# Gated-delta layer: head-major DRAM layout for the cumulative gate rows, and an earlier, separate load of each head's decay matrix

A Trainium2 kernel in Tile, reviewed for correctness before it was run.

## The reference

~~~python
import math
import jax, jax.numpy as jnp
from jax import lax
import numpy as np
D_MODEL = 1024
BATCH = 1
SEQ = 1024
DEPTH = 2
N_A_LAYERS = DEPTH // 2
N_B_LAYERS = DEPTH - N_A_LAYERS
EPS = 1e-6
A_HEADS = 8
A_DK = 128
A_DV = 256
A_QK_W = A_HEADS * A_DK
A_V_W = A_HEADS * A_DV
A_CONV_CH = 2 * A_QK_W + A_V_W
A_IN_W = A_CONV_CH + A_V_W + 2 * A_HEADS
CONV_W = 4
CHUNK = 64
B_Q_HEADS = 32
B_KV_HEADS = 4
B_GROUP = B_Q_HEADS // B_KV_HEADS
B_HD = 64
B_W = B_Q_HEADS * B_HD
B_KV_W = B_KV_HEADS * B_HD
WINDOW = 128
BLOCK = 128
N_BUCKETS = 32
MAX_DIST = 128
kernel_name = "yoco_gated_deltanet_swa_sink_hybrid"
def rms_norm(x, g):
    xf = x.astype(jnp.float32)
    y = xf * lax.rsqrt(jnp.mean(xf * xf, axis=-1, keepdims=True) + EPS)
    return (y * g.astype(jnp.float32)).astype(x.dtype)
def l2_norm(x):
    xf = x.astype(jnp.float32)
    return xf * lax.rsqrt(jnp.sum(xf * xf, axis=-1, keepdims=True) + EPS)
def causal_depthwise_conv(x, w):
    c = x.shape[-1]
    return lax.conv_general_dilated(
        x, w[:, None, :].astype(x.dtype), window_strides=(1,),
        padding=[(CONV_W - 1, 0)], dimension_numbers=("NWC", "WIO", "NWC"),
        feature_group_count=c)
def chunk_gated_delta_rule(q, k, v, g, beta):
    B, T, H, _ = q.shape
    N = T // CHUNK
    def chunks(t):
        return t.reshape(B, N, CHUNK, H, -1).transpose(0, 1, 3, 2, 4)
    q, k, v = chunks(q), chunks(k), chunks(v)
    g = jnp.cumsum(g.reshape(B, N, CHUNK, H).transpose(0, 1, 3, 2), axis=-1)
    beta = beta.reshape(B, N, CHUNK, H).transpose(0, 1, 3, 2)
    tri = jnp.tril(jnp.ones((CHUNK, CHUNK), dtype=bool))
    strict = jnp.tril(jnp.ones((CHUNK, CHUNK), dtype=bool), -1)
    decay = jnp.exp(jnp.where(tri, g[..., :, None] - g[..., None, :], -jnp.inf))
    kk = jnp.einsum("bnhcd,bnhsd->bnhcs", k, k)
    lower = jnp.where(strict, beta[..., :, None] * kk * decay, 0.0)
    rhs = jnp.concatenate([v * beta[..., None], k * (beta * jnp.exp(g))[..., None]], axis=-1)
    sol = lax.linalg.triangular_solve(lower, rhs, left_side=True, lower=True, unit_diagonal=True)
    u, w = sol[..., :A_DV], sol[..., A_DV:]
    qk = jnp.einsum("bnhcd,bnhsd->bnhcs", q, k) * decay
    q_dec = q * jnp.exp(g)[..., None]
    k_dec = k * jnp.exp(g[..., -1:] - g)[..., None]
    g_last = jnp.exp(g[..., -1])
    def step(S, inp):
        qk_i, qd_i, kd_i, u_i, w_i, gl_i = inp
        v_new = u_i - jnp.einsum("bhck,bhkv->bhcv", w_i, S)
        o = jnp.einsum("bhck,bhkv->bhcv", qd_i, S) + jnp.einsum("bhcs,bhsv->bhcv", qk_i, v_new)
        S = S * gl_i[..., None, None] + jnp.einsum("bhck,bhcv->bhkv", kd_i, v_new)
        return S, o
    xs = tuple(t.swapaxes(0, 1) for t in (qk, q_dec, k_dec, u, w, g_last))
    S0 = jnp.zeros((B, H, A_DK, A_DV), jnp.float32)
    _, o = lax.scan(step, S0, xs)
    return o.transpose(1, 0, 3, 2, 4).reshape(B, T, H, A_DV)
def gated_deltanet_mixer(h, w_in, conv_w, a_log, dt_bias, o_gain, w_out):
    B, T, _ = h.shape
    proj = h @ w_in
    qkv, z, ab = jnp.split(proj, [A_CONV_CH, A_CONV_CH + A_V_W], axis=-1)
    qkv = jax.nn.silu(causal_depthwise_conv(qkv, conv_w))
    q, k, v = jnp.split(qkv, [A_QK_W, 2 * A_QK_W], axis=-1)
    q = l2_norm(q.reshape(B, T, A_HEADS, A_DK)) * (A_DK ** -0.5)
    k = l2_norm(k.reshape(B, T, A_HEADS, A_DK))
    v = v.reshape(B, T, A_HEADS, A_DV).astype(jnp.float32)
    b_logit, a_logit = jnp.split(ab.astype(jnp.float32), 2, axis=-1)
    beta = jax.nn.sigmoid(b_logit)
    g = -jnp.exp(a_log.astype(jnp.float32)) * jax.nn.softplus(a_logit + dt_bias.astype(jnp.float32))
    o = chunk_gated_delta_rule(q, k, v, g, beta)
    o = rms_norm(o, o_gain) * jax.nn.silu(z.reshape(B, T, A_HEADS, A_DV).astype(jnp.float32))
    return o.reshape(B, T, A_V_W).astype(h.dtype) @ w_out
def shared_kv(x, kv_norm, w_kv, k_gain):
    B, T, _ = x.shape
    nb = T // BLOCK
    kv = rms_norm(x, kv_norm) @ w_kv
    k, v = jnp.split(kv, 2, axis=-1)
    k = rms_norm(k.reshape(B, T, B_KV_HEADS, B_HD), k_gain)
    v = v.reshape(B, T, B_KV_HEADS, B_HD)
    def band(t):
        tb = t.reshape(B, nb, BLOCK, B_KV_HEADS, B_HD)
        prev = jnp.concatenate([jnp.zeros_like(tb[:, :1]), tb[:, :-1]], axis=1)
        return jnp.concatenate([prev, tb], axis=2)
    return band(k), band(v)
def t5_causal_bucket(dist):
    n = np.maximum(dist, 0)
    max_exact = N_BUCKETS // 2
    large = max_exact + (np.log(np.maximum(n, 1) / max_exact) / np.log(MAX_DIST / max_exact)
                         * (N_BUCKETS - max_exact)).astype(np.int64)
    large = np.minimum(large, N_BUCKETS - 1)
    return np.where(n < max_exact, n, large).astype(np.int32)
def band_bias_and_mask(rel_bias, seq):
    nb = seq // BLOCK
    qi = np.arange(BLOCK)[:, None]
    s = np.arange(2 * BLOCK)[None, :]
    dist = qi + BLOCK - s
    in_window = (dist >= 0) & (dist < WINDOW)
    bias = rel_bias.astype(jnp.float32)[jnp.asarray(t5_causal_bucket(dist))]
    bias = bias.transpose(2, 0, 1).reshape(B_KV_HEADS, B_GROUP, BLOCK, 2 * BLOCK)
    key_pos = np.arange(nb)[:, None] * BLOCK - BLOCK + s
    mask = in_window[None] & (key_pos >= 0)[:, None, :]
    return bias, jnp.asarray(mask)
def swa_sink_mixer(h, w_in, q_gain, sinks, w_out, k_band, v_band, bias, mask):
    B, T, _ = h.shape
    nb = T // BLOCK
    q, z = jnp.split(h @ w_in, 2, axis=-1)
    q = rms_norm(q.reshape(B, T, B_Q_HEADS, B_HD), q_gain) * (B_HD ** -0.5)
    q = q.reshape(B, nb, BLOCK, B_KV_HEADS, B_GROUP, B_HD)
    logits = jnp.einsum("bnqkgd,bnskd->bnkgqs", q, k_band).astype(jnp.float32) + bias
    logits = jnp.where(mask[None, :, None, None], logits, -jnp.inf)
    sink = sinks.astype(jnp.float32).reshape(B_KV_HEADS, B_GROUP)[..., None, None]
    m = jnp.maximum(jnp.max(logits, axis=-1, keepdims=True), sink)
    p = jnp.exp(logits - m)
    probs = p / (jnp.sum(p, axis=-1, keepdims=True) + jnp.exp(sink - m))
    o = jnp.einsum("bnkgqs,bnskd->bnqkgd", probs.astype(v_band.dtype), v_band)
    o = o.reshape(B, T, B_W) * jax.nn.silu(z)
    return o @ w_out
def setup_inputs(seed: int = 0) -> dict:
    key = jax.random.key(seed)
    ks = jax.random.split(key, 20)
    f = jnp.float32
    D = D_MODEL
    nA, nB = N_A_LAYERS, N_B_LAYERS
    def nrm(k, shape, scale):
        return jax.random.normal(k, shape, f) * scale
    dt = jnp.exp(jax.random.uniform(ks[5], (nA, A_HEADS), f, math.log(1e-3), math.log(1e-1)))
    return {
        "x": nrm(ks[0], (BATCH, SEQ, D), 1.0),
        "a_norm": 1.0 + nrm(ks[1], (nA, D), 0.02),
        "a_w_in": nrm(ks[2], (nA, D, A_IN_W), D ** -0.5),
        "a_conv": nrm(ks[3], (nA, CONV_W, A_CONV_CH), CONV_W ** -0.5),
        "a_A_log": jnp.log(jax.random.uniform(ks[4], (nA, A_HEADS), f, 1.0, 16.0)),
        "a_dt_bias": dt + jnp.log(-jnp.expm1(-dt)),
        "a_o_gain": 1.0 + nrm(ks[6], (nA, A_DV), 0.02),
        "a_w_out": nrm(ks[7], (nA, A_V_W, D), A_V_W ** -0.5),
        "kv_norm": 1.0 + nrm(ks[8], (D,), 0.02),
        "w_kv": nrm(ks[9], (D, 2 * B_KV_W), D ** -0.5),
        "k_gain": 1.0 + nrm(ks[10], (B_HD,), 0.02),
        "rel_bias": nrm(ks[11], (N_BUCKETS, B_Q_HEADS), 0.5),
        "b_norm": 1.0 + nrm(ks[12], (nB, D), 0.02),
        "b_w_in": nrm(ks[13], (nB, D, 2 * B_W), D ** -0.5),
        "b_q_gain": 1.0 + nrm(ks[14], (nB, B_HD), 0.02),
        "b_sinks": nrm(ks[15], (nB, B_Q_HEADS), 0.5),
        "b_w_out": nrm(ks[16], (nB, B_W, D), B_W ** -0.5),
    }
def reference(x, a_norm, a_w_in, a_conv, a_A_log, a_dt_bias, a_o_gain, a_w_out,
              kv_norm, w_kv, k_gain, rel_bias,
              b_norm, b_w_in, b_q_gain, b_sinks, b_w_out):
    bias, mask = band_bias_and_mask(rel_bias, x.shape[1])
    k_band = v_band = None
    for layer in range(DEPTH):
        if layer < N_A_LAYERS:
            i = layer
            x = x + gated_deltanet_mixer(rms_norm(x, a_norm[i]), a_w_in[i], a_conv[i], a_A_log[i],
                                         a_dt_bias[i], a_o_gain[i], a_w_out[i])
            if layer == N_A_LAYERS - 1:
                k_band, v_band = shared_kv(x, kv_norm, w_kv, k_gain)
        else:
            j = layer - N_A_LAYERS
            x = x + swa_sink_mixer(rms_norm(x, b_norm[j]), b_w_in[j], b_q_gain[j], b_sinks[j],
                                   b_w_out[j], k_band, v_band, bias, mask)
    return x
_drawn_inputs = setup_inputs
def setup_inputs(seed=0):
    import zlib
    import numpy as np
    out = dict(_drawn_inputs(seed))
    spreads = {}
    factors = {'a_norm': 3.064,
     'a_o_gain': 5.371,
     'kv_norm': 8.0,
     'k_gain': 8.0,
     'b_norm': 8.0,
     'b_q_gain': 8.0,
     'b_sinks': 186.642}
    for name, (base, spread) in spreads.items():
        noise = np.random.default_rng([zlib.crc32(name.encode()), seed]).standard_normal(out[name].shape)
        drawn = base * np.exp(spread * noise) if base else spread * noise
        out[name] = __import__('jax').numpy.asarray(drawn.astype(out[name].dtype))
    for name, factor in factors.items():
        out[name] = (out[name] * factor).astype(out[name].dtype)
    return out
~~~

## The kernel before

This version passed the check below.

Parts that the change does not touch are left out, as marked.

~~~python
from contextlib import ExitStack
import numpy as np
import concourse.bass as bass
import concourse.tile as tile
from concourse import mybir
F32 = mybir.dt.float32
F32R = mybir.dt.float32r
I32 = mybir.dt.int32
BF16 = mybir.dt.bfloat16
F16 = mybir.dt.float16
AF = mybir.ActivationFunctionType
ALU = mybir.AluOpType
AX = mybir.AxisListType
PSUM = bass.MemoryType.PSUM
DRAM = bass.MemoryType.DRAM
P = 128
T = 1024
D = 1024
NB = T // P
KT = D // P
AH = 8
NEG = -1.0e30
EPS = 1e-6
WAIT = {"kq": 0.7, "mask": 4.05, "level": 1.37, "fix": 2.05, "merge": 1.04, "row": 0.99, "new": 1.02, "state": 0.86, "low": 0.23}
WAIT_SUM = 4 * WAIT["kq"] + 1 * WAIT["mask"] + 10 * WAIT["level"] + 3 * WAIT["fix"] + 3 * WAIT["merge"] + 7 * WAIT["row"] + 8 * WAIT["new"] + 7 * WAIT["state"] + 7 * WAIT["low"]
LEVELS = (1, 2, 4, 8, 16, 32)
C_ID = 0
C_TRI = 129
C_ID2 = 257
C_SAME = 321
C_GRP = C_SAME + P
C_MSK = C_GRP + 16
C_W = C_MSK + 64 * len(LEVELS)
C_UP = C_TRI - 1
# ... lines 35 to 52 left out
class Kernel:
    def __init__(self, tc, ins, out, stop=None):
        self.tc, self.nc, self.I, self.out, self.stop = tc, tc.nc, ins, out, stop
        self.tasks, self.clock = [], 0
        self.ogT = None
    def later(self, delay, fn):
        self.tasks.append((self.clock + delay, fn))
        self.tasks.sort(key=lambda t: t[0])
# ... lines 61 to 67 left out
    def interleave(self, front, back, share, ahead=100):
# ... lines 69 to 80 left out
        for _ in back:
            pass
    def f32(self, ap):
        return ap.bitcast(F32)
    def rsqrt(self, pool, x, shape, name):
        nc = self.nc
        y = pool.tile(shape, F32, name=name + "y")
        t = pool.tile(shape, F32, name=name + "t")
# ... lines 89 to 98 left out
    def weight(self, src, shape, gain=None):
# ... lines 100 to 104 left out
        raw = view(self.wraw.tile([P, 1024], F32, name="wraw"))
        nc.sync.dma_start(raw, src)
        hi = view(pool.tile([P, 1024], F32R, name="whi"))
        lo = view(pool.tile([P, 1024], F32R, name="wlo"))
# ... lines 109 to 138 left out
    def consts(self, ctx):
        nc, tc, I = self.nc, self.tc, self.I
        cp = ctx.enter_context(tc.tile_pool(name="const", bufs=1))
        self.cp = cp
        self.cst = cp.tile([P, C_MSK], F32, name="cst")
        nc.scalar.dma_start(self.cst, I["cst"][:, 0:C_MSK])
        self.ident = self.cst[:, C_ID:C_ID + P]
        self.identr = cp.tile([P, P], F32R, name="identr")
# ... lines 147 to 149 left out
        self.mskh = cp.tile([P, 64 * (1 + len(LEVELS))], F16, name="mskh")
        nc.vector.tensor_copy(self.mskh[:, 0:64], self.id2)
    def bcast_rows(self, ap, n):
        return bass.AP(tensor=ap.tensor, offset=ap.offset, ap=[[0, P], [1, n]])
    def norm_half(self, half, xs, gain_col, tiles, stage, junk=None, wide=False, first=0):
        nc, N = self.nc, len(xs)
        ss = stage.tile([P, 4], F32, name="nss", bufs=2)[:, 0:N]
        if junk is None:
            junk = [stage.tile([P, D], BF16, name="sq", bufs=1)]
# ... lines 159 to 176 left out
        def turn(k):
            ps = self.dps.tile([P, 512], F32, name=tiles[k % len(tiles)])[:, 0:N * P]
# ... lines 179 to 190 left out
    def hT_tiles(self, hp):
        return [(hp.tile([P, KT, 512], F32R, name=f"hh{i}"), hp.tile([P, KT, 512], F32R, name=f"hl{i}"))
                for i in range(2)]
    def layer_a(self):
        nc, tc, I = self.nc, self.tc, self.I
        with ExitStack() as ctx:
            self.up = ctx.enter_context(tc.tile_pool(name="up", bufs=2))
            self.mm = ctx.enter_context(tc.tile_pool(name="mm", bufs=2, space=PSUM))
            self.dps = ctx.enter_context(tc.tile_pool(name="dps", bufs=2, space=PSUM))
            sm = self.sm = ctx.enter_context(tc.tile_pool(name="sm", bufs=2))
            self.ga = ga = ctx.enter_context(tc.tile_pool(name="gates", bufs=1))
            self.dl = dl = ctx.enter_context(tc.tile_pool(name="dl", bufs=1))
            self.dls = [self.dl0, ctx.enter_context(tc.tile_pool(name="dl1", bufs=1))]
            xv = I["x"].rearrange("o (n p) d -> (o n) p d", p=P)
            late = self.late
            def load_x(half):
                pool = self.dls[half]
                a, b = pool.tile([P, 2, D], F32, name="kq"), pool.tile([P, 2, D], F32, name="vt")
# ... lines 209 to 216 left out
            junk = [dl.tile([P, D], F32, name=i) for i in ("qh", "ql")]
            small = dl.tile([P, D], F32, name="xt")
# ... lines 219 to 223 left out
            dtb = ga.tile([P, 8], F32, name="dtb")
            nc.scalar.dma_start(dtb, self.bcast_rows(I["a_dt_bias"], 8))
            nA = ga.tile([P, 8], F32, name="nA")
            nc.scalar.dma_start(nA, self.bcast_rows(I["a_A_log"], 8))
            abw = ga.tile([P, KT, 16], F32, name="abw")
            nc.scalar.dma_start(abw, self.win[:, :, 6144:6160])
            self.gcol = gcol = ga.tile([P, 10], F32, name="gcol")
# ... lines 231 to 234 left out
            ps = self.mm.tile([P, 512], F32, name="mm")
            nc.tensor.transpose(out=ps[:, 0:10], in_=rows2, identity=self.ident[0:10, 0:10])
            nc.scalar.copy(out=gcol, in_=ps[:, 0:10])
            self.cw = cw = ga.tile([P, 4, 32], F32, name="cw")
            ps = self.mm.tile([P, 512], F32, name="mm")
            nc.tensor.transpose(out=ps[:, 0:P], in_=rows, identity=self.ident)
            nc.scalar.copy(out=cw.rearrange("p t b -> p (t b)"), in_=ps[:, 0:P])
            h0 = self.head_blocks(0)
            for b in (0, 1):
                h0[b].w = self.ready.pop(0)
            for half in range(2):
                if half:
                    turns = self.norm_half(1, xs, lambda k: gcol[:, k:k + 1], ("tr", "kqp"), sm, junk)
                gens = [h0[b].half(half, 0 if half else 14, 1 if half else 2) for b in (0, 1)]
                for k in range(len(turns) + 2):
# ... lines 250 to 262 left out
            self.b_consts(dl.tile([P, D], F32, name="lt"))
            self.lh = ga.tile([P, NB, P], F16, name="lhd")
            nc.gpsimd.memset(self.lh, 0.0)
            for _ in self.chain([self.head_in(0, h0), self.head_z(0, self.nxt, (0,))]):
                pass
            for h in range(AH):
                cur = self.cur
                back = []
                if h + 1 < AH:
                    back.append(self.head_in(h + 1))
                if h not in late:
                    back.append(self.head_z(h, cur, (0, 1) if h else (1,)))
                if h + 1 == AH:
                    back += [self.head_z(i, None) for i in late]
                    self.first = self.og_tiles(self.dl0, "kq", "vt")
                    self.og_load(self.ogT, 0, 0, self.first, self.raws)
                blocks = (4 if h + 1 < AH else 2 * len(late) + 2) + (0 if h in late or h + 1 == AH else 2 if h else 1)
                spare = 0.99 if h in late else 6 if h + 1 == AH else 10
                share = (10.4 * blocks - spare) / WAIT_SUM
                self.interleave(self.head_delta(h, cur), self.chain(back), share)
                self.later(2, lambda h=h, c=cur: self.head_out(h, c, h in late))
            self.flush()
    @staticmethod
# ... lines 286 to 288 left out
    def gates(self, raw, dtb, nA):
        nc, ga, sm = self.nc, self.ga, self.sm
        wab = ga.tile([P, KT, 32], F32R, name="wab")
        nc.vector.tensor_copy(wab[:, :, 0:16], raw)
        nc.vector.tensor_tensor(out=wab[:, :, 16:32], in0=raw, in1=self.f32(wab[:, :, 0:16]), op=ALU.subtract)
        pt = self.dps.tile([P, NB, 32], F32, name="tr")
        for half in range(2):
            hh, hl = self.hT[half]
            ps = self.mm.tile([P, 512], F32, name="mm")
            for k in range(KT):
                nc.tensor.matmul(ps[0:32, :], wab[:, k, :], hh[:, k, :], start=(k == 0), stop=False)
                if half == 0 and k < 7:
                    self.tick()
            for k in range(KT):
                nc.tensor.matmul(ps[0:16, :], wab[:, k, 0:16], hl[:, k, :], start=False, stop=(k == KT - 1))
            abT = sm.tile([P, 512], F32, name="zs", bufs=4)
            nc.scalar.copy(out=abT[0:32, :], in_=ps[0:32, :])
            def tr(abT=abT, half=half):
                for c in range(4):
                    nc.tensor.transpose(out=pt[:, half * 4 + c, :], in_=abT[0:32, c * P:(c + 1) * P],
                                        identity=self.ident[0:32, 0:32])
            self.later(1, tr)
        self.later(1, lambda: self.gate_math(pt, dtb, nA))
    def gate_math(self, pt, dtb, nA):
        nc, ga = self.nc, self.ga
        sh = [P, NB, 8]
        ab2 = ga.tile([P, NB, 32], F32, name="ab2")
        nc.scalar.copy(out=ab2, in_=pt)
        ab = ga.tile([P, NB, 16], F32, name="ab")
        nc.vector.tensor_tensor(out=ab, in0=ab2[:, :, 0:16], in1=ab2[:, :, 16:32], op=ALU.add)
        u = ga.tile(sh, F32, name="gt_u")
        nc.vector.tensor_tensor(out=u, in0=ab[:, :, 8:16], in1=dtb.unsqueeze(1).broadcast_to(sh), op=ALU.add)
        v = ga.tile(sh, F32, name="gt_v")
        nc.vector.tensor_scalar(out=v, in0=u, scalar1=-1.0, scalar2=None, op0=ALU.mult)
        nc.vector.tensor_tensor(out=v, in0=u, in1=v, op=ALU.min)
        e = ga.tile(sh, F32, name="gt_e")
        nc.scalar.activation(out=e, in_=v, func=AF.Exp)
        s = ga.tile(sh, F32, name="gt_s")
        nc.vector.tensor_scalar(out=s, in0=e, scalar1=2.0, scalar2=None, op0=ALU.add)
        nc.vector.reciprocal(s, s)
        nc.vector.tensor_tensor(out=s, in0=s, in1=e, op=ALU.mult)
        s2 = ga.tile(sh, F32, name="gt_s2")
# ... lines 331 to 338 left out
        nc.vector.scalar_tensor_tensor(out=v, in0=u, scalar=0.0, in1=v, op0=ALU.max, op1=ALU.add)
        nc.scalar.activation(out=nA, in_=nA, func=AF.Exp)
        self.g = ga.tile(sh, F32, name="g")
        nc.vector.scalar_tensor_tensor(out=self.g, in0=v, scalar=-1.0, in1=nA.unsqueeze(1).broadcast_to(sh),
                                       op0=ALU.mult, op1=ALU.mult)
        eb = ga.tile(sh, F32, name="gt_b")
        nc.scalar.activation(out=eb, in_=ab[:, :, 0:8], func=AF.Exp, scale=-1.0)
        nc.vector.tensor_scalar(out=eb, in0=eb, scalar1=1.0, scalar2=None, op0=ALU.add)
        self.beta = ga.tile(sh, F32, name="beta")
        nc.vector.reciprocal(self.beta, eb)
        self.nbeta = ga.tile(sh, F32, name="nbeta")
        nc.vector.tensor_scalar(out=self.nbeta, in0=self.beta, scalar1=-1.0, scalar2=None, op0=ALU.mult)
        self.later(20, self.gate_sums)
    def gate_sums(self):
        nc, ga = self.nc, self.ga
        sh = [P, NB, 8]
        tri = self.cst[:, C_TRI:C_TRI + P]
        ps = self.dps.tile([P, 2, 64], F32, name="tr")
# ... lines 357 to 360 left out
        self.G = ga.tile(sh, F32, name="G")
        nc.scalar.copy(out=self.G.rearrange("p n h -> p (n h)"), in_=ps[:, 0, :])
        gl = ga.tile(sh, F32, name="gl")
        nc.scalar.copy(out=gl.rearrange("p n h -> p (n h)"), in_=ps[:, 1, :])
        self.later(2, self.gate_rows)
        self.egl = ga.tile(sh, F32, name="egl")
        nc.scalar.activation(out=self.egl, in_=gl, func=AF.Exp)
        self.kdec = ga.tile(sh, F32, name="kdec")
        nc.vector.tensor_tensor(out=gl, in0=gl, in1=self.G, op=ALU.subtract)
        nc.scalar.activation(out=self.kdec, in_=gl, func=AF.Exp)
        self.mG = ga.tile(sh, F32, name="mG")
        nc.vector.tensor_scalar(out=self.mG, in0=self.G, scalar1=-1.0, scalar2=None, op0=ALU.mult)
        self.neG = ga.tile(sh, F32, name="neG")
        self.eG = ga.tile(sh, F32, name="eG")
        nc.scalar.activation(out=self.eG, in_=self.G, func=AF.Exp)
        nc.vector.tensor_scalar(out=self.neG, in0=self.eG, scalar1=-1.0, scalar2=None, op0=ALU.mult)
    def gate_rows(self):
        nc = self.nc
        ps = self.dps.tile([P, 512], F32, name="tr")
        nc.tensor.transpose(out=ps[0:64, 0:P], in_=self.G.rearrange("p n h -> p (n h)"), identity=self.ident)
        rows = self.sm.tile([P, 512], F32, name="zs", bufs=4)
        nc.scalar.copy(out=rows[0:64, 0:P], in_=ps[0:64, 0:P])
        nc.sync.dma_start(self.gd, rows[0:64, 0:P])
    class ConvBlock:
        def __init__(self, K, blk, sink):
            self.K, self.blk, self.sink, self.prev, self.w = K, blk, sink, None, None
        def half(self, half, lag=0, parts=1):
            K, blk = self.K, self.blk
            nc, cw = K.nc, K.cw
            if self.w is None:
                self.w = K.take()
            ps = K.mm.tile([P, 512], F32, name="mm")
# ... lines 393 to 395 left out
            u = K.up.tile([P, 515], F32, name="u", bufs=3)
            if half == 0:
                nc.gpsimd.memset(u[:, 0:3], 0.0)
            else:
                nc.gpsimd.tensor_copy(u[:, 0:3], self.prev[:, 512:515])
            nc.scalar.copy(out=u[:, 3:515], in_=ps)
            self.prev = u
            def conv():
                acc = K.up.tile([P, 512], F32, name="acc")
                nc.gpsimd.tensor_scalar(out=acc, in0=u[:, 3:515], scalar1=cw[:, 3, blk:blk + 1], scalar2=1.0,
                                        op0=ALU.mult, op1=ALU.mult)
                for t in (2, 1, 0):
# ... lines 408 to 410 left out
            if lag:
                K.later(lag, conv)
            else:
                conv()
    def head_tiles(self, h):
        dl, sm = self.dls[h % 2], self.sm
        H = self.nxt
        H.kq = dl.tile([P, NB, 2, P], F32, name="kq")
        H.vt = dl.tile([P, NB, 256], F32, name="vt")
        H.kt = dl.tile([P, NB, P], F32, name="kt")
        H.dm = dl.tile([P, NB, P], F32, name="dm")
        H.ssk = sm.tile([P, NB], F32, name="ssk")
        H.ssq = sm.tile([P, NB], F32, name="ssq")
    def head_blocks(self, h):
# ... lines 425 to 427 left out
        H = self.nxt = H()
        LAG = 8
        def transposes(src):
            ps = dps.tile([P, 4, P], F32, name="tr")
# ... lines 432 to 434 left out
        def norms(src, dst, half):
            for c in range(4):
                junk = sm.tile([P, P], BF16, name="junk", bufs=1)
                nc.scalar.activation(out=junk, in_=src(c), func=AF.Square,
                                     accum_out=dst[:, half * 4 + c:half * 4 + c + 1])
        def q_sink(half, acc):
            hs = slice(half * 4, half * 4 + 4)
            def f():
                dst = H.kq[:, hs, 1, :]
                nc.scalar.activation(out=dst, in_=acc.rearrange("p (c t) -> p c t", c=4), func=AF.Silu)
                nc.scalar.activation(out=acc.rearrange("p (c t) -> p c t", c=4), in_=dst, func=AF.Square)
                sq = sm.tile([P, 16, 32], F32, name="sqT", bufs=1)
                nc.vector.transpose(out=sq.rearrange("p c d -> p (c d)"), in_=acc)
                part = sm.tile([P, 16], F32, name="part", bufs=2)
                nc.vector.tensor_reduce(out=part, in_=sq, op=ALU.add, axis=AX.X)
                def g():
                    ps = dps.tile([P, 512], F32, name="tr")[:, 0:16]
                    nc.tensor.matmul(ps, self.same, part, start=True, stop=True)
                    nc.vector.tensor_tensor(out=part, in0=ps, in1=self.group, op=ALU.mult)
                    nc.vector.tensor_reduce(out=H.ssq[:, half * 4:half * 4 + 4],
                                            in_=part.rearrange("p (n g) -> p n g", g=4), op=ALU.add, axis=AX.X)
                self.later(16, g)
            f()
        def k_sink(half, acc):
            def f():
                hs = slice(half * 4, half * 4 + 4)
                nc.scalar.activation(out=acc, in_=acc, func=AF.Silu)
                def g():
                    ps = transposes(lambda c: acc[:, c * P:(c + 1) * P])
                    nc.scalar.copy(out=H.kt[:, hs, :], in_=ps)
                    norms(lambda c: H.kt[:, half * 4 + c, :], H.ssk, half)
                    if half:
                        self.keys_normed(H)
                self.later(LAG, g)
            f()
        def v_sink(vb):
            def s(half, acc):
                nc.scalar.activation(out=acc, in_=acc, func=AF.Silu)
                def g():
                    ps = transposes(lambda c: acc[:, c * P:(c + 1) * P])
                    nc.scalar.copy(out=H.vt[:, half * 4:half * 4 + 4, vb * P:(vb + 1) * P], in_=ps)
                self.later(LAG, g)
            return s
        k = self.ConvBlock(self, 8 + h, k_sink)
        q = self.ConvBlock(self, h, q_sink)
        return k, q, v_sink
    def keys_normed(self, H):
# ... lines 482 to 485 left out
        def g(half):
            ps = dps.tile([P, 4, P], F32, name="tr")
            for c in range(4):
                nc.tensor.transpose(out=ps[:, c, :], in_=H.kt[:, half * 4 + c, :], identity=self.ident)
            nc.scalar.copy(out=H.kq[:, half * 4:half * 4 + 4, 0, :], in_=ps)
        self.later(18, lambda: g(0))
        self.later(18, lambda: g(1))
    def decays(self, h, H):
        nc, gd = self.nc, self.gd
        nc.sync.dma_start(H.dm, bass.AP(tensor=gd.tensor, offset=gd.offset + h * P, ap=[[0, P], [8 * P, NB], [1, P]]))
        nc.gpsimd.affine_select(out=H.dm, in_=H.dm, pattern=[[0, NB], [1, P]], compare_op=ALU.is_ge, fill=NEG,
                                base=0, channel_multiplier=-1)
        for n in range(NB):
            nc.scalar.activation(out=H.dm[:, n, :], in_=H.dm[:, n, :], func=AF.Exp, bias=self.mG[:, n, h:h + 1])
    def head_in(self, h, started=None):
        if started is None:
            k, q, v_sink = self.head_blocks(h)
            self.head_tiles(h)
            H = self.nxt
            for half in range(2):
                yield from k.half(half)
            for half in range(2):
                yield from q.half(half)
        else:
            k, q, v_sink = started
            H = self.nxt
        v = [None, None]
        for vb in range(2):
            v[vb] = self.ConvBlock(self, 16 + 2 * h + vb, v_sink(vb))
            for half in range(2):
                yield from v[vb].half(half)
                if (vb, half) == ((0, 0) if started is None else (1, 0)):
                    self.later(1, lambda: self.decays(h, H))
        self.cur = H
    def split(self, x, ph, hi, pl, lo):
        nc = self.nc
        hi, lo = (p.tile([P, NB, P], F32R, name=t, bufs=1) for p, t in ((ph, hi), (pl, lo)))
        nc.gpsimd.tensor_scalar(out=hi, in0=x, scalar1=1.0, scalar2=1.0, op0=ALU.mult, op1=ALU.mult)
        nc.vector.tensor_tensor(out=lo, in0=x, in1=self.f32(hi), op=ALU.subtract)
        return hi, lo
# ... lines 526 to 530 left out
    def head_delta(self, h, H):
        nc, dl, sm, dps = self.nc, self.dl, self.sm, self.dps
        kq, kt, vt, dm = H.kq, H.kt, H.vt, H.dm
        sh = [P, NB, 64]
        lt = dl.tile([P, NB, P], F32, name="lt", bufs=1)
        for n2 in range(NB // 2):
            ps = dps.tile([P, 2, 2, P], F32, name="kqp")
# ... lines 538 to 540 left out
            for c in range(2):
                n = n2 * 2 + c
                nc.vector.scalar_tensor_tensor(out=lt[:, n, :], in0=ps[:, c, 0, :], scalar=self.nbeta[:, n, h:h + 1],
                                               in1=dm[:, n, :], op0=ALU.mult, op1=ALU.mult)
            sl = slice(n2 * 2, n2 * 2 + 2)
            nc.vector.tensor_tensor(out=dm[:, sl, :], in0=ps[:, :, 1, :], in1=dm[:, sl, :], op=ALU.mult)
            yield WAIT["kq"]
        lh = sm.tile(sh, F16, name="lh", bufs=1)
        for r in (0, 64):
            nc.scalar.copy(out=lh[r:r + 64, :, :], in_=lt[r:r + 64, :, r:r + 64])
        nc.gpsimd.affine_select(out=lt, in_=lt, pattern=[[0, NB], [1, P]], compare_op=ALU.is_gt, fill=0.0, base=0,
                                channel_multiplier=-1)
        qh, ql = self.split(kq[:, :, 1, :], dl, "qh", dl, "ql")
        nc.gpsimd.tensor_tensor(out=kt, in0=kt, in1=self.kdec[:, :, h:h + 1].broadcast_to([P, NB, P]), op=ALU.mult)
        blocks = [(n, r) for n in range(NB) for r in (0, 64)]
        def prod(lhs, rhs):
            ps = dps.tile(sh, F32, name="kqp")
# ... lines 558 to 560 left out
        def whole(d, x):
            ps = dps.tile(sh, F32, name="kqp")
# ... lines 563 to 565 left out
        def part(t):
            return lambda n, r: t[r:r + 64, n, :]
        def const(j):
            return self.mskh[:, 64 * j:64 * j + 64].unsqueeze(1).broadcast_to(sh)
        def swap(name, t):
            o = sm.tile(sh, F16, name=name, bufs=1)
# ... lines 572 to 575 left out
        Z = swap("Z", lh)
        nc.vector.tensor_tensor(out=Z, in0=Z, in1=const(1), op=ALU.mult)
        X = sm.tile(sh, F16, name="X", bufs=1)
        nc.vector.tensor_tensor(out=X, in0=Z, in1=const(0), op=ALU.add)
        XT = swap("XT", X)
        yield WAIT["mask"]
        pair = [P, 2, NB, 64]
        w = sm.tile(pair, F32, name="w0", bufs=1)
        Xf, XTf = w[:, 0], w[:, 1]
        for lv, b in enumerate(LEVELS[1:], 2):
            y = whole(self.lh, X)
            Z = sm.tile(sh, F16, name="Z", bufs=1)
# ... lines 588 to 590 left out
            if b < 32:
                nc.vector.tensor_tensor(out=X, in0=px, in1=X, op=ALU.add)
                XT = swap("XT", X)
# ... lines 594 to 598 left out
        w = sm.tile(pair, F32, name="w1", bufs=1)
        Ef, Zf = w[:, 0], w[:, 1]
        y = prod(lambda n, r: lt[r:r + 64, n, r:r + 64], part(Xf))
        nc.gpsimd.tensor_tensor(out=Ef, in0=self.id2.unsqueeze(1).broadcast_to(sh), in1=Xf, op=ALU.subtract)
        Eh, XTh = (sm.tile(sh, F16, name=i, bufs=1) for i in ("Z", "XT"))
        nc.scalar.copy(out=XTh, in_=XTf)
# ... lines 605 to 611 left out
        xt = dl.tile([P, NB, P], F32, name="xt", bufs=1)
        nc.gpsimd.memset(xt[64:128, :, 0:64], 0.0)
        for r in (0, 64):
            rs = slice(r, r + 64)
            nc.vector.tensor_tensor(out=xt[rs, :, rs], in0=y[rs, :, :], in1=XTf[rs, :, :], op=ALU.add)
        yield WAIT["fix"]
        ps = dps.tile(sh, F32, name="kqp")
# ... lines 619 to 622 left out
        ps = dps.tile(sh, F32, name="kqp")
# ... lines 624 to 627 left out
        ps = dps.tile(sh, F32, name="kqp")
# ... lines 629 to 632 left out
        kth, ktl = self.split(kt, sm, "w0", dl, "lt")
        dmh, dml = self.split(dm, sm, "w1", dl, "dml")
        H.o = o = vt
        sso = sm.tile([P, NB], F32, name="sso")
        wide = [P, 256]
        Sh, Sl, vh, vl = (sm.tile(wide, F32R, name=i, bufs=1) for i in ("X", "XT", "Z", "lh"))
        po = [None, None]
        def inside(n):
# ... lines 641 to 645 left out
            junk = sm.tile([P, 256], BF16, name="junk2", bufs=1)
            nc.scalar.activation(out=junk, in_=o[:, n, :], func=AF.Square, accum_out=sso[:, n:n + 1])
        S = None
        for n in range(NB):
            po[n % 2] = dps.tile([P, 2, 256], F32, name="kqp")
            if n:
                ps = dps.tile([P, 512], F32, name="sc")[:, 0:256]
                nc.tensor.matmul(ps, kq[:, n, 0, :], S, start=True, stop=True)
                r = sm.tile(wide, F32, name="r")
# ... lines 655 to 660 left out
            ps = dps.tile([P, 512], F32, name="sc")[:, 0:256]
            nc.tensor.matmul(ps, xt[:, n, :], r, start=True, stop=True)
            beta = self.beta[:, n, h:h + 1]
            nc.scalar.activation(out=vh, in_=ps, func=AF.Copy, scale=beta)
            nc.vector.scalar_tensor_tensor(out=vl, in0=ps, scalar=beta, in1=self.f32(vh), op0=ALU.mult,
                                           op1=ALU.subtract)
# ... lines 667 to 670 left out
            if n < NB - 1:
                ps = dps.tile([P, 512], F32, name="sc")[:, 0:256]
# ... lines 673 to 676 left out
                S2 = sm.tile(wide, F32, name="S")
# ... lines 678 to 682 left out
                S = S2
# ... lines 684 to 690 left out
    def head_out(self, h, H, late):
# ... lines 692 to 696 left out
        def g(half, vb):
            pt = dps.tile([P, 4, P], F32, name="tr")
# ... lines 699 to 702 left out
            if late:
                zs = self.up.tile([P, 512], F32, name="acc")
# ... lines 705 to 712 left out
    def head_z(self, h, H, vbs=(0, 1)):
# ... lines 714 to 716 left out
        for vb in vbs:
            w = self.take()
            for half in range(2):
                ps = self.mm.tile([P, 512], F32, name="mm")
                yield from self.gemm_ct(ps, w, half)
                if H is not None:
                    zs = H.zs[vb, half] = sm.tile([P, 512], F32, name="zs", bufs=4)
                    nc.scalar.activation(out=zs, in_=ps, func=AF.Silu)
                else:
                    zs = self.up.tile([P, 512], F32, name="acc")
                    nc.scalar.activation(out=zs, in_=ps, func=AF.Silu)
                    dst = self.ogT[2 * h + vb, :, half * 512:(half + 1) * 512]
                    on = self.up.tile([P, 512], F32, name="acc")
# ... lines 730 to 733 left out
    def og_tiles(pool, a, b):
        return pool.tile([P, 4, 512], F32R, name=a), pool.tile([P, 4, 512], F32R, name=b)
# ... lines 736 to 745 left out
    def out_proj(self, og, resid, cur, tiles, raws, px, acc, dst, finish):
        nc = self.nc
        for half in range(2):
            xs, nxt = [], []
            for cp in range(2):
                cs = slice(cp * 512, cp * 512 + 512)
                ps = [acc.tile([P, 2, 256], F32, name="acc") for _ in range(4)]
                for k4 in range(4):
                    oh, ol = cur[k4]
                    for b in range(2):
                        hi, lo = self.take()
                        if cp == 0 and (k4, b) == (2, 0):
                            self.flush()
                            for c in range(4):
                                xs.append(px.tile([P, D], F32, name="xo", bufs=4))
# ... lines 761 to 779 left out
    def b_consts(self, st):
# ... lines 781 to 787 left out
        self.gcolb = cp.tile([P, 16], F32, name="gcolb")
        self.sink = sink = cp.tile([P, 32], F32, name="sink")
        nc.sync.dma_start(sink, self.bcast_rows(I["b_sinks"], 32))
        self.kg = kg = cp.tile([P, 64], F32, name="kg")
# ... lines 792 to 799 left out
        ps = self.dps.tile([P, 512], F32, name="tr")
        nc.tensor.transpose(out=ps[:, 0:16], in_=rows, identity=self.ident[0:16, 0:16])
        nc.scalar.copy(out=self.gcolb, in_=ps[:, 0:16])
        ps = self.dps.tile([P, 512], F32, name="tr")
# ... lines 804 to 818 left out
    def kv_part(self, part, ws, ns, pool, tag):
        nc, sb = self.nc, self.sb
        for n in ns:
            ps = pool.tile([P, 512], F32, name=tag)[:, 0:256]
            yield from self.gemm_tc(ps, ws, n)
            if part == 0:
                nc.scalar.copy(out=self.kn[:, n, :], in_=ps)
                sq = sb.tile([P, 8, 64], F32, name="sq", bufs=1)[:, 0:4, :]
# ... lines 827 to 840 left out
    def key_stack(self, g):
        nc, bp = self.nc, self.bp
        kh = bp.tile([P, T], F32R, name="kh")
        kl = bp.tile([P, T], F32R, name="kl")
        def steps():
            for half in range(2):
                hs = slice(half * 512, half * 512 + 512)
                dup = bp.tile([P, 4, 2, 64], F32, name="dup", bufs=1)
# ... lines 849 to 851 left out
                ps = self.aps.tile([P, 512], F32, name="tp", bufs=3)
# ... lines 853 to 862 left out
    def layer_b(self, last):
        nc, I, bp = self.nc, self.I, self.bp
        self.up = self.cst[:, C_UP:C_UP + P]
        self.neg = bp.tile([P, 1], F32, name="neg", bufs=1)
        nc.gpsimd.memset(self.neg, NEG)
        X = self.groups
# ... lines 869 to 880 left out
        raws = lambda j: bp.tile([P, 2, 512], F32, name="qr", bufs=3)
# ... lines 882 to 900 left out
    def b_bias(self, X):
        tb = self.btab
        X.bias = self.bp.tile([P, 4, P], F32, name="bias")
        self.nc.sync.dma_start(X.bias, bass.AP(tensor=tb.tensor, offset=tb.offset + 4 * X.hg * P * 256 + 127,
                                               ap=[[255, P], [P * 256, 4], [1, P]]))
    def b_q(self, X):
        nc, bp, sb = self.nc, self.bp, self.sb
        ws = [self.take(), self.take()]
        for half in range(2):
            qr = bp.tile([P, 4, 256], F32, name="qr", bufs=3)
            ss = sb.tile([P, 4, 4], F32, name="ssqb")
            for c in range(4):
                n = half * 4 + c
                if c % 2 == 0:
                    ps = self.mm.tile([P, 2, 256], F32, name="mm")
# ... lines 916 to 920 left out
                sq = sb.tile([P, 8, 64], F32, name="sq", bufs=1)
# ... lines 922 to 929 left out
    def b_z(self, X, j):
        nc, bp = self.nc, self.bp
        w = self.take()
        for half in range(2):
            ps = self.mm.tile([P, 512], F32, name="mm")
            yield from self.gemm_ct(ps, w, half)
            zs = bp.tile([P, 512], F32, name="zs", bufs=4)
# ... lines 937 to 939 left out
    def b_gate(self, X):
        nc = self.nc
        for j, half, zs in X.zs:
            nc.scalar.activation(out=zs, in_=zs, func=AF.Silu)
        for j, half, zs in X.zs:
            nc.vector.tensor_tensor(out=zs, in0=X.ot[half][:, j, :], in1=zs, op=ALU.mult)
            nc.sync.dma_start(self.og2[2 * X.hg + j, :, half * 512:half * 512 + 512], zs)
    def b_attend(self, groups):
        nc, bp, sb, aps = self.nc, self.bp, self.sb, self.aps
        blocks = [(X, n) for X in groups for n in range(NB)]
        qh, qT, Ls, pTs = {}, {}, {}, {}
        def q_up(i):
# ... lines 952 to 954 left out
            t = qh[i] = bp.tile([P, 4, 2, 64], F32R, name="qh")
            nc.gpsimd.tensor_scalar(out=t[:, :, 0, :], in0=qv[:, c, :, :], scalar1=1.0, scalar2=1.0,
                                    op0=ALU.mult, op1=ALU.mult)
            nc.vector.tensor_tensor(out=t[:, :, 1, :], in0=qv[:, c, :, :], in1=self.f32(t[:, :, 0, :]),
                                    op=ALU.subtract)
        def q_turn(i):
            t = qh.pop(i)
            ps = aps.tile([P, 4, P], F32R, name="tp", bufs=3)
# ... lines 963 to 965 left out
            qT[i] = bp.tile([P, 4, P], F32R, name="qT")
            nc.scalar.copy(out=qT[i], in_=self.f32(ps))
        def logits(i):
# ... lines 969 to 974 left out
            L = Ls[i] = bp.tile([P, 4, P], F32, name="lsb", bufs=3)
            m = sb.tile([P, 4], F32, name="m")
            two = [P, 2, P]
            for pr in range(2):
                ps = aps.tile([P, 2, 256], F32, name="lg")
# ... lines 980 to 985 left out
                for j in range(2):
                    e = 2 * pr + j
                    nc.vector.tensor_tensor_reduce(out=L[:, e, :], in0=ps[:, j, P:256], in1=X.bias[:, e, :],
                                                   scale=1.0, scalar=sk[:, e:e + 1], op0=ALU.add, op1=ALU.max,
                                                   accum_out=m[:, e:e + 1])
            nm = sb.tile([P, 4], F32, name="nm")
            nc.vector.tensor_scalar(out=nm, in0=m, scalar1=-1.0, scalar2=None, op0=ALU.mult)
            se = sb.tile([P, 4], F32, name="se")
            nc.vector.tensor_tensor(out=se, in0=sk, in1=m, op=ALU.subtract)
            nc.scalar.activation(out=se, in_=se, func=AF.Exp)
            den = sb.tile([P, 4], F32, name="den")
            for e in range(4):
                nc.scalar.activation(out=L[:, e, :], in_=L[:, e, :], func=AF.Exp, bias=nm[:, e:e + 1],
                                     accum_out=den[:, e:e + 1])
            nc.vector.tensor_tensor(out=den, in0=den, in1=se, op=ALU.add)
            nc.vector.reciprocal(den, den)
            nc.gpsimd.tensor_tensor(out=L, in0=L, in1=den.unsqueeze(2).broadcast_to([P, 4, P]), op=ALU.mult)
        def turn(i):
            L = Ls.pop(i)
            ps = aps.tile([P, 4, P], F32, name="tp", bufs=3)
# ... lines 1006 to 1008 left out
            if blocks[i][1]:
                pT = pTs[i][0] = bp.tile([P, 4, P], F32, name="pT0")
                nc.scalar.copy(out=pT, in_=ps)
                nc.gpsimd.affine_select(out=pT, in_=pT, pattern=[[0, 4], [-1, P]], compare_op=ALU.is_gt, fill=0.0,
                                        base=0, channel_multiplier=1)
            pT = pTs[i][1] = bp.tile([P, 4, P], F32, name="pT1")
            nc.vector.tensor_tensor(out=pT, in0=ps,
                                    in1=self.cst[:, C_TRI:C_TRI + P].unsqueeze(1).broadcast_to([P, 4, P]), op=ALU.mult)
        def values(i):
            X, n = blocks[i]
            g, c = X.hg // 2, n % 4
            if c == 0:
                X.ot.append(bp.tile([P, 2, 512], F32, name="ot", bufs=4))
            po = aps.tile([P, 2, P], F32, name="pv", bufs=1)
# ... lines 1023 to 1043 left out
        yield 2.5
        fill = (1.2, 1.2, 0.6, 0.6, 1.2)
        steps = iter(())
        for i, (X, n) in enumerate(blocks):
            turn(i)
            yield fill[0]
            if i + 3 <= last:
                q_turn(i + 3)
            if i + 4 <= last:
                q_up(i + 4)
            yield fill[1]
            if i + 2 <= last:
                logits(i + 2)
            yield fill[2]
            if X.hg < 7:
                nxt = groups[X.hg + 1]
# ... lines 1060 to 1062 left out
                next(steps, None)
            yield fill[3]
            if i:
                values(i - 1)
            yield fill[4]
        values(last)
    def run(self):
        nc, tc, I = self.nc, self.tc, self.I
        with ExitStack() as ctx:
            dr = ctx.enter_context(tc.tile_pool(name="dr", bufs=1, space=DRAM))
            if self.ogT is None:
                self.ogT = dr.tile([16, P, T], F32, name="ogT")
            self.og2 = dr.tile([16, P, T], F32, name="og2")
            self.gd = dr.tile([NB * 8, P], F32, name="gd")
            self.btab = dr.tile([32, P, 256], F32, name="btab")
            x1d = dr.tile([NB, P, D], F32, name="x1d")
            ctx.enter_context(tc.manual_schedule(engines={mybir.EngineType.PE}))
            self.wraw = ctx.enter_context(tc.tile_pool(name="wraw", bufs=2))
            self.consts(ctx)
            self.wsp = ctx.enter_context(tc.tile_pool(name="wsp", bufs=2))
# ... lines 1083 to 1086 left out
            pool = lambda c, name, bufs=1, **kw: c.enter_context(
                tc.tile_pool(name=name, bufs=bufs, reuse_waits="tile", **kw))
            xv = I["x"].rearrange("o (n p) d -> (o n) p d", p=P)
            with ExitStack() as c1:
                hp = pool(c1, "hT")
                self.hT = self.hT_tiles(hp)
                with ExitStack() as c2:
                    self.dl0 = pool(c2, "dl0", side="right")
                    self.raws = lambda j: self.dl0.tile([P, 2, 512], F32, name=("kt", "dm")[j])
                    self.layer_a()
                    if self.stop is not None:
                        return
                    b1 = pool(c1, "b1")
                    self.kn = b1.tile([P, NB, 256], F32, name="kn")
                    self.vv = b1.tile([P, NB, 256], F32, name="vv")
                    self.sskb = b1.tile([P, NB, 4], F32, name="sskb")
# ... lines 1103 to 1109 left out
                    def finish(half, xs):
                        with tc.high_priority(offset=40):
                            turns = self.norm_half(half, xs, None, ("tr",), st, None, half == 1)
                        for j, f in enumerate(turns):
                            self.later((15, 10)[half] + (2, .8)[half] * j, f)
                    def tiles(k4):
                        return self.og_tiles(po, f"oh{k4}", f"ol{k4}") if k4 else self.og_tiles(self.dl0, "kq", "vt")
# ... lines 1117 to 1142 left out
                with ExitStack() as c2:
                    px = pool(c2, "px2", 2)
                    self.out_proj(self.og2, x1d, last, lambda k4: last[k4],
                                  lambda j: px.tile([P, 2, 512], F32, name="oraw"), px, pool(c2, "acc2", 6, space=PSUM), ov,
                                  lambda half, xs: None)
    def weights(self):
        I = self.I
        rows = lambda name: I[name].rearrange("o (k p) c -> p (o k) c", p=P)
        bin_ = rows("b_w_in")
        col = lambda w, b, gain: (w[:, :, b * P:(b + 1) * P], [KT, P], gain)
        four = lambda w, k, c, gain: (w[:, 4 * k:4 * k + 4, c * 256:c * 256 + 256], [4, 256], gain)
        gain = lambda j: self.gcolb[:, 4 * j:4 * j + 4]
        for h in range(AH):
            for b in (8 + h, h, 16 + 2 * h, 17 + 2 * h):
                yield col(self.win, b, None)
            if h == 0:
                yield col(self.win, 32, None)
            if h == 1:
                yield col(self.win, 33, None)
            for i in ([h - 1] if h > 1 and h - 1 not in self.late else []) + ([AH - 1, *self.late] if h == AH - 1 else []):
                for b in (32 + 2 * i, 33 + 2 * i):
                    yield col(self.win, b, None)
        for _ in range(2):
            for c in (0, 2):
                for k in range(4):
                    for b in range(2):
                        yield four(rows("a_w_out"), k, c + b, None)
        wkv = I["w_kv"].rearrange("(k p) c -> p k c", p=P)
        for c in range(2):
# ... lines 1172 to 1179 left out
        for _ in range(2):
            for c in (0, 2):
                for k in range(4):
                    for b in range(2):
                        yield four(rows("b_w_out"), k, c + b, None)
    def dump(self, name, ap):
        self.nc.sync.dma_start(self.dbg[name], ap)
_INS = ["x", "a_norm", "a_w_in", "a_conv", "a_A_log", "a_dt_bias", "a_o_gain", "a_w_out", "kv_norm", "w_kv", "k_gain",
        "rel_bias", "b_norm", "b_w_in", "b_q_gain", "b_sinks", "b_w_out"]
def kernel(**inputs):
# ... lines 1190 to 1195 left out
    ins = {n[3:]: nc.dram_tensor(n, a.shape, mybir.dt.from_np(a.dtype), kind="ExternalInput").ap()
           for n, a in arrays.items()}
    out = nc.dram_tensor("out_dram", (1, T, D), F32, kind="ExternalOutput").ap()
# ... lines 1199 to 1203 left out
~~~

## The change

The cumulative gates are stored in DRAM head-major, so that one head's eight chunks form one contiguous run of 1024 values and the broadcast into `dm` reads 4 KiB rows. The load is split from the mask and exponentials and issued at the start of a head's input projection, so its DMA latency is hidden well before `decays` needs it. The first head, whose gates are still being computed then, issues its load later, during the value blocks. `keep_in_program_order` holds the mask and the first exponential at their intended places on GpSimd and ScalarE, although their data now arrives sooner.

~~~diff
--- before.py
+++ after.py
@@ -379,9 +379,10 @@
         ps = self.dps.tile([P, 512], F32, name="tr")
         nc.tensor.transpose(out=ps[0:64, 0:P], in_=self.G.rearrange("p n h -> p (n h)"), identity=self.ident)
         rows = self.sm.tile([P, 512], F32, name="zs", bufs=4)
         nc.scalar.copy(out=rows[0:64, 0:P], in_=ps[0:64, 0:P])
-        nc.sync.dma_start(self.gd, rows[0:64, 0:P])
+        for n in range(NB):
+            nc.sync.dma_start(self.gd[:, n, :], rows[8 * n:8 * n + 8, 0:P])
     class ConvBlock:
         def __init__(self, K, blk, sink):
             self.K, self.blk, self.sink, self.prev, self.w = K, blk, sink, None, None
         def half(self, half, lag=0, parts=1):
@@ -489,20 +490,26 @@
                 nc.tensor.transpose(out=ps[:, c, :], in_=H.kt[:, half * 4 + c, :], identity=self.ident)
             nc.scalar.copy(out=H.kq[:, half * 4:half * 4 + 4, 0, :], in_=ps)
         self.later(18, lambda: g(0))
         self.later(18, lambda: g(1))
+    def decays_load(self, h, H):
+        gd = self.gd
+        self.nc.sync.dma_start(H.dm, bass.AP(tensor=gd.tensor, offset=gd.offset + h * T, ap=[[0, P], [1, T]]))
     def decays(self, h, H):
-        nc, gd = self.nc, self.gd
-        nc.sync.dma_start(H.dm, bass.AP(tensor=gd.tensor, offset=gd.offset + h * P, ap=[[0, P], [8 * P, NB], [1, P]]))
-        nc.gpsimd.affine_select(out=H.dm, in_=H.dm, pattern=[[0, NB], [1, P]], compare_op=ALU.is_ge, fill=NEG,
-                                base=0, channel_multiplier=-1)
+        nc, tc = self.nc, self.tc
+        cut = nc.gpsimd.affine_select(out=H.dm, in_=H.dm, pattern=[[0, NB], [1, P]], compare_op=ALU.is_ge, fill=NEG,
+                                      base=0, channel_multiplier=-1)
+        tc.keep_in_program_order(cut)
         for n in range(NB):
-            nc.scalar.activation(out=H.dm[:, n, :], in_=H.dm[:, n, :], func=AF.Exp, bias=self.mG[:, n, h:h + 1])
+            e = nc.scalar.activation(out=H.dm[:, n, :], in_=H.dm[:, n, :], func=AF.Exp, bias=self.mG[:, n, h:h + 1])
+            if n == 0:
+                tc.keep_in_program_order(e)
     def head_in(self, h, started=None):
         if started is None:
             k, q, v_sink = self.head_blocks(h)
             self.head_tiles(h)
             H = self.nxt
+            self.decays_load(h, H)
             for half in range(2):
                 yield from k.half(half)
             for half in range(2):
                 yield from q.half(half)
@@ -513,8 +520,10 @@
         for vb in range(2):
             v[vb] = self.ConvBlock(self, 16 + 2 * h + vb, v_sink(vb))
             for half in range(2):
                 yield from v[vb].half(half)
+                if started is not None and (vb, half) == (0, 1):
+                    self.later(1, lambda: self.decays_load(h, H))
                 if (vb, half) == ((0, 0) if started is None else (1, 0)):
                     self.later(1, lambda: self.decays(h, H))
         self.cur = H
     def split(self, x, ph, hi, pl, lo):
@@ -1072,9 +1081,9 @@
             dr = ctx.enter_context(tc.tile_pool(name="dr", bufs=1, space=DRAM))
             if self.ogT is None:
                 self.ogT = dr.tile([16, P, T], F32, name="ogT")
             self.og2 = dr.tile([16, P, T], F32, name="og2")
-            self.gd = dr.tile([NB * 8, P], F32, name="gd")
+            self.gd = dr.tile([AH, NB, P], F32, name="gd")
             self.btab = dr.tile([32, P, 256], F32, name="btab")
             x1d = dr.tile([NB, P, D], F32, name="x1d")
             ctx.enter_context(tc.manual_schedule(engines={mybir.EngineType.PE}))
             self.wraw = ctx.enter_context(tc.tile_pool(name="wraw", bufs=2))
~~~

## The check

The check is the build for the chip, then a run in the instruction-level simulator with its race detector on. The run must end, and the outputs must be finite and agree with the reference within bounds. The ways it can end:

A. it passes
B. a data race: two accesses to the same memory (SBUF, PSUM or DRAM) that nothing orders, a PSUM bank conflict among them
C. a semaphore race: a wait that different increments can meet, or an increment or clear that is not ordered with a wait and can change what the wait sees
D. deadlock or hang: instructions wait on each other for ever, whether the build finds the cycle, the simulator stops, or the run times out
E. NaN or inf turns up in an output or on the way
F. wrong values: finite, but they differ from the reference by more than the check allows
G. a read of memory that was never written or still holds another tile's data, or an access out of bounds
H. the build refuses the kernel: no space, an operand or instruction that the hardware rules do not allow, or a check of the builder such as low-precision accumulation
I. the chip stops the program with an error

## The review, before the run

**Layout.** `gate_rows` transposes `"p n h -> p (n h)"`, so row `8*n + h` holds chunk n of head h. `self.gd[:, n, :]` is `[8, 128]` with head stride 1024, and `rows[8*n:8*n+8, 0:P]` supplies heads 0 to 7 of that chunk. The load starts at `h*T` and reads 1024 contiguous values, which is n-major then position. This agrees with `dm[:, n, :]`. The eight stores cover all 64 rows once. Safe.

**Shapes.** The load's destination is `[P, NB, P]` and its source is `[[0, P], [1, T]]`. Element counts and order agree, but the ranks differ. A strict shape check in the builder would refuse this. It is a small risk.

**Reuse of `dm`.** Each pool in `dls` has one `dm` slot, alternating by head parity. `decays_load(h)` is traced while `head_delta(h-1)` is interleaved, so the readers of head h-2 (`self.split(dm, ...)`) are already traced. The earlier first write waits for their release. The `raws` use of tag `dm` at h = 7 follows head 6's last use. Safe.

**Program-order pins.** Both pinned instructions depend only on earlier traced work: the load, `self.mG` and the mask. No cycle is visible.

**Heads 1 to 7.** Their loads start after head 0's value blocks and one z block, about 48 ticks past the gates. `gd` is written by then. Safe.

**Head 0 is the place that deserves the least trust.** Tile derives read-after-write order from the order in which the code is traced. The store to `gd` must therefore be traced before any load of it. Both are deferred through `later`, so the ticks decide.

- Let C be the clock when `gates` returns. `self.later(1, lambda: self.gate_math(...))` runs at C+1.
- `self.later(20, self.gate_sums)` runs at C+21.
- `self.later(2, self.gate_rows)` runs at C+23. Only here is `gd` written.

A projection half appears to be eight ticks, one per k tile. `LAG = 8`, the eight-tile contraction and the 10.4 budget per two-half block all fit this: 48 matmuls of 512 columns at about 216 ns give 10.4 µs. The body of `gemm_ct` is not shown, so this is an inference.

In the started path, value block 0 ends its second half at C+16. The new line `if started is not None and (vb, half) == (0, 1): self.later(1, ...decays_load...)` therefore runs at C+17, six ticks before the store.

The old code loaded at `(1, 0)`, which is C+25 and just after C+23. That is the earliest half boundary that works, which would explain why head 0 was given it instead of `(0, 0)`. The mask and exponentials stay at C+25, so `mG` from C+21 is still in time. Only the load moved across the store.

If so, the load is the first access to the `gd` tile, with no writer for Tile to order it after. It reads DRAM that was never written. The later stores would merely be ordered behind the read. Either the build objects to a tile read before its first write, or the simulator sees unwritten bytes. If neither objects, NaN goes through `Exp` into `dm` and then into `lt`.

The escape would be more than eight ticks per half (eleven or more suffice), or extra ticks between `gates` and `head_in(0, h0)`. The visible code shows neither: `b_consts` and the `lh` memset appear to add none.

**Numerics.** The masked lanes still get `NEG`, and the exponential keeps the same bias. Nothing changes if the load is correctly ordered.

Chances: A 0.27, B 0.04, C 0.01, D 0.05, E 0.13, F 0.03, G 0.38, H 0.08, I 0.01.

Forecast: G.

## The result

The version produced NaN or inf.

~~~text
NonfiniteError: gd_59 has 131072 nan elements, 100%
~~~

## The repair

A later version passed the same check. Against the failing version:

~~~diff
--- before.py
+++ after.py
@@ -515,21 +515,21 @@
                 yield from q.half(half)
         else:
             k, q, v_sink = started
             H = self.nxt
         v = [None, None]
         for vb in range(2):
             v[vb] = self.ConvBlock(self, 16 + 2 * h + vb, v_sink(vb))
             for half in range(2):
                 yield from v[vb].half(half)
-                if started is not None and (vb, half) == (0, 1):
-                    self.later(1, lambda: self.decays_load(h, H))
                 if (vb, half) == ((0, 0) if started is None else (1, 0)):
+                    if started is not None:
+                        self.later(1, lambda: self.decays_load(h, H))
                     self.later(1, lambda: self.decays(h, H))
         self.cur = H
     def split(self, x, ph, hi, pl, lo):
         nc = self.nc
         hi, lo = (p.tile([P, NB, P], F32R, name=t, bufs=1) for p, t in ((ph, hi), (pl, lo)))
         nc.gpsimd.tensor_scalar(out=hi, in0=x, scalar1=1.0, scalar2=1.0, op0=ALU.mult, op1=ALU.mult)
         nc.vector.tensor_tensor(out=lo, in0=x, in1=self.f32(hi), op=ALU.subtract)
         return hi, lo
     def three(self, ps, wh, wl, mh, ml):
~~~

## Why

The fault is where head 0's load of `gd` is traced. The change split the load out of `decays` and, in `head_in`, queued it for the started head with `if started is not None and (vb, half) == (0, 1):` and `self.later(1, lambda: self.decays_load(h, H))`. Before the change, head 0's load was the first instruction of `decays`, queued at `(1, 0)`, one half later.

The data comes from a chain of deferred calls. `gates` ends with `self.later(1, lambda: self.gate_math(pt, dtb, nA))`. `gate_math` ends with `self.later(20, self.gate_sums)`. `gate_sums` queues `self.later(2, self.gate_rows)`, and only `gate_rows` writes `gd`. If the clock is C when `gates` returns, the stores are traced at C+23.

Let a projection half take t ticks, with no extra ticks between `gates` and `head_in(0, h0)`. The `(0, 1)` load is traced at C+2t+1 and the `(1, 0)` point at C+3t+1. The failure and the passing repair fit t from 8 to 10. With t = 8 the load falls at C+17, six ticks before the stores, and the `(1, 0)` point falls at C+25, two ticks after them.

Tile orders a read after the writes already traced. When the load is traced there are none, so it waits for no store, and the later stores can only be ordered behind it. The simulator fills unwritten memory with NaN, and the load reads that.

The message agrees. `gd` itself holds 64 × 128 = 8192 values. The load's access pattern `[[0, P], [1, T]]` names 128 × 1024 = 131072 elements, which is the number reported. At 100% NaN, none of the eight stores had landed before the read. The new layout does not explain this: the eight stores cover all 64 rows of `gd`, so a load inside it that is ordered after them finds no unwritten value.

The repair removes the `(0, 1)` condition and queues the load inside the `(1, 0)` condition, just before `decays`. Both have delay 1 and the same clock. `later` sorts by time with a stable sort, so the load is traced first and `decays` after it. The stores are now traced before the load, so Tile makes the load wait for them. That cures the fault; it does not merely silence the check.

The repair leaves the head-major `gd`, the eight stores, the contiguous load, the two `keep_in_program_order` calls and the early load of heads 1 to 7 as they were, and that version passed. None of them caused this failure.

The value of t is not shown, because `gemm_ct` and the caller of `gates` are left out. The message does not name the head. That it was head 0 follows from the repair, which touches only the started path.

## On a chip

The fault would also do harm on a chip: head 0's load would copy whatever that DRAM held before into `dm`, and `Exp` would in general turn it into wrong decays for head 0, which reach the output through the output projection, with no error to be expected. This rests on the code, where nothing makes the load wait for the stores; no chip run is shown.

## The review in hindsight

The review named the cause and chose another letter. The step that found it was the tick count: stores at C+23, load at C+17, and the remark that `(1, 0)` at C+25 is the earliest half boundary that works. The repair moves the load to exactly that point.

The letter went wrong in "Either the build objects to a tile read before its first write, or the simulator sees unwritten bytes. If neither objects, NaN goes through `Exp` into `dm` and then into `lt`." This treated an unwritten-memory complaint as the likely first report and put NaN last, as something found downstream. In this simulator, memory never written holds NaN. `gd` was not yet written, so the load's own source was NaN and was reported at `gd`, before any `Exp`. The review gave E 0.13 and G 0.38, although its own finding pointed at NaN being read.

Its rank concern did not come true, and its checks of layout, `dm` reuse and heads 1 to 7 are borne out: the repaired version keeps those lines and passes.

## What to carry to other kernels

When a load is moved earlier, find the store that feeds it and compare where the two are traced, not where they appear in the file. With deferred calls, add up every delay in the producer's chain and set the sum against the consumer's tick. A dependency tracker that works by tracing order gives no wait to a read traced before its write. Check the special path for the first trip on its own, since the steady path can be right while it is wrong.
